# A change to a kernel

A Trainium2 kernel in Tile. Each change is traced through the code before it is run; then its result is given, and at the end why.

## The inputs

From the reference program:

~~~python
D_MODEL = 1024
BATCH = 1
SEQ = 1024
DEPTH = 2
DEC_BATCH = 1
DEC_SEQ = 512
PAST_LEN = 128
N_EVEN = (DEPTH + 1) // 2
N_ODD = DEPTH // 2
BLOCK = 128
ROPE_THETA = 10000.0
EPS = 1e-6
HEAD_DIM = 64
CONV_CH = D_MODEL // 2
CONV_WIDTH = 31
SWA_HEADS = (D_MODEL // 2) // HEAD_DIM
SWA_KV_HEADS = 2
WINDOW = 128
DIFF_HEADS = (D_MODEL // 2) // (2 * HEAD_DIM)
DIFF_WIDTH = DIFF_HEADS * 2 * HEAD_DIM
SSM_INNER = D_MODEL // 2
SSM_HEAD_DIM = 64
SSM_HEADS = SSM_INNER // SSM_HEAD_DIM
SSM_GROUPS = 2
SSM_STATE = 128
SSM_CONV = 5
SSM_CHUNK = 128
SSM_CONV_DIM = SSM_INNER + 2 * SSM_GROUPS * SSM_STATE
EVEN_SPLITS = (2 * CONV_CH, CONV_CH, SWA_HEADS * HEAD_DIM, SWA_KV_HEADS * HEAD_DIM,
               SWA_KV_HEADS * HEAD_DIM, SWA_HEADS * HEAD_DIM)
ODD_SPLITS = (DIFF_WIDTH, DIFF_WIDTH, DIFF_WIDTH, DIFF_WIDTH,
              SSM_INNER, SSM_CONV_DIM, SSM_HEADS, SSM_HEADS)
IN_EVEN = sum(EVEN_SPLITS)
IN_ODD = sum(ODD_SPLITS)
F32 = jnp.float32
~~~

The reference program's inputs, by name, type and shape:

~~~text
x_prompt: float32 [1, 1024, 1024]
x_sample: float32 [1, 512, 1024]
norm_g: float32 [2, 1024]
w_in0: float32 [1, 1024, 2816]
conv_w: float32 [1, 31, 512]
conv_b: float32 [1, 512]
conv_ln_g: float32 [1, 512]
conv_ln_b: float32 [1, 512]
sink: float32 [1, 8]
w_out0: float32 [1, 1024, 1024]
w_in1: float32 [1, 1024, 3600]
lambda_q1: float32 [1, 64]
lambda_k1: float32 [1, 64]
lambda_q2: float32 [1, 64]
lambda_k2: float32 [1, 64]
diff_norm_g: float32 [1, 128]
ssm_conv_w: float32 [1, 5, 1024]
ssm_conv_b: float32 [1, 1024]
dt_bias_f: float32 [1, 8]
dt_bias_b: float32 [1, 8]
a_log_f: float32 [1, 8]
a_log_b: float32 [1, 8]
d_skip: float32 [1, 8]
ssm_norm_g: float32 [1, 512]
w_out1: float32 [1, 1024, 1024]
final_norm_g: float32 [1024]
~~~

## The kernel

This version passes the check below. Parts that the changes do not touch are left out, as marked.

~~~python
import math
from contextlib import ExitStack
import numpy as np
import concourse.bass as bass
import concourse.tile as tile
from concourse import mybir
from concourse._compat import with_exitstack
F32 = mybir.dt.float32
F32R = mybir.dt.float32r
AF = mybir.ActivationFunctionType
ALU = mybir.AluOpType
AX = mybir.AxisListType
PSUM = bass.MemoryType.PSUM
DRAM = bass.MemoryType.DRAM
P = 128
DM = 1024
KT = DM // P
CH = 512
# ... lines 19 to 21 left out
PC_G0, PC_G1, PC_GF, PC_CB, PC_LG, PC_LB = 0, 8, 16, 24, 28, 32
PC_CW = 36
PC_SB = PC_CW + 124
PC_SW = PC_SB + 8
PC_DG = PC_SW + 40
PC_SG = PC_DG + 1
PC_DTB = PC_SG + 4
PC_AL = PC_DTB + 1
NPRM = PC_AL + 1
# ... lines 31 to 42 stand in the diff
@with_exitstack
def trunk_kernel(ctx, tc, x_p, x_s, w0, w1, wdt, wo0, wo1, prm_d, row_d, cos_d, sin_d, cst_d, dlt_d, y_p, y_s):
    nc = tc.nc
    V, S, G, T_ = nc.vector, nc.scalar, nc.gpsimd, nc.tensor
    dma = nc.sync.dma_start
    def pool(name, bufs, **kw):
        return ctx.enter_context(tc.tile_pool(name=name, bufs=bufs, **kw))
    cp = pool("cp", 1)
    wp = pool("wp", 3)
    tp = pool("tp", 2)
    xp = pool("xp", 6)
    dp = pool("dp", 1, space=DRAM)
    pp = pool("pp", 1, space=PSUM)
    cnt = [0]
# ... lines 57 to 63 stand in the diff
        st = ExitStack()
        if name is not None:
            ph["sb"], ph["ps"] = PHASES[name]
            kw = {} if not ph.get("on") else {"reuse_waits": "tile"}
            ph["on"] = True
            ph["sbp"] = st.enter_context(tc.tile_pool(name="s" + name, bufs=1, **kw))
            ph["psp"] = st.enter_context(tc.tile_pool(name="p" + name, bufs=1, space=PSUM, **kw))
        ph["stack"] = st
    def sb(tag, shape, dt=F32):
        if tag in SHARED:
# ... lines 74 to 85 stand in the diff
    def x16():
        return xp.tile([P, KT, CH], F32R, tag="x16", name=nm("x16"))
    def tiny(n, tag, bufs=3):
        return tp.tile([P, n], F32, tag=tag, name=nm(tag), bufs=bufs)
    def const(shape, name, src=None, dt=F32):
        t = cp.tile(list(shape), dt, tag=name, name=name)
        if src is not None:
            dma(out=t, in_=src)
        return t
    def dram(shape, name, dt=F32):
        return dp.tile(list(shape), dt, tag=name, name=name)
    PAIR = (P, 2, CH)
    QUAD = (P, 4, P)
    HEADS = (P, 8, 64)
    prm = const([P, NPRM], "prm", prm_d)
# ... lines 101 to 109 left out
    def xin(g):
        s, c = CHUNKS[g]
        return SQ[s][0].rearrange("(k p) t -> p k t", p=P)[:, :, c * CH:(c + 1) * CH]
    def yout(g):
        s, c = CHUNKS[g]
        return SQ[s][1].rearrange("(k p) t -> p k t", p=P)[:, :, c * CH:(c + 1) * CH]
    def pos(g):
        c = CHUNKS[g][1]
        return slice(c * CH, (c + 1) * CH)
    def tok(g):
        return slice(g * CH, (g + 1) * CH)
    TT = 3 * CH
    NBT = TT // P
    R = NBT * 8
    x1d = dram([P, KT, TT], "x1d")
    x2d = dram([P, KT, TT], "x2d")
    catd = [dram([P, KT, TT], f"cat{i}d") for i in range(2)]
    qd = [dram([4, P, TT], f"q{i}d") for i in range(2)]
    kd = [dram([1 if i == 0 else 4, P, TT], f"k{i}d") for i in range(2)]
    vd = [dram([1 if i == 0 else 4, P, NBT, P], f"v{i}d") for i in range(2)]
# ... lines 130 to 136 stand in the diff
    def rstd_of(ssq, n, scale):
        v = tiny(12, "v")
        V.tensor_scalar(out=v[:, 0:n], in0=ssq, scalar1=scale, scalar2=EPS, op0=ALU.mult, op1=ALU.add)
        r = tiny(12, "r")
        G.tensor_tensor(out=r[:, 0:n], in0=v[:, 0:n], in1=mhalf[:, 0:n], op=ALU.pow)
        return r
    def tok_sum(slabs, n=4):
        acc = pm("ms", (P, 12))[:, 0:n]
        for t in range(n):
            for i, sl in enumerate(slabs):
# ... lines 147 to 163 stand in the diff
                                   in1=bc, op0=ALU.mult, op1=ALU.mult)
    def wide(tag="y6"):
        return sb(tag, (P, 3, CH)) if tag == "y6" else sb("a", (P, 3, CH + 30))[:, :, 0:CH]
    def norm_first(g):
        x, acc = [], None
        for k, n in ((0, 3), (3, 3), (6, 2)):
            t = wide()[:, 0:n, :]
            dma(out=t, in_=xin(g)[:, k:k + n, :])
            sq = wide("a")[:, 0:n, :]
            S.activation(out=sq, in_=t, func=AF.Square)
            if acc is None:
                acc = sq
            else:
                V.tensor_tensor(out=acc[:, 0:n, :], in0=acc[:, 0:n, :], in1=sq, op=ALU.add)
            x += [(t, k, n)]
        V.tensor_tensor(out=acc[:, 0, :], in0=acc[:, 0, :], in1=acc[:, 2, :], op=ALU.add)
        bc = tok_bcast(rstd_of(tok_sum([acc[:, 0, :], acc[:, 1, :]]), 4, 1.0 / DM))
        xh, xl = x16(), x16()
        for t, k, n in x:
            scaled(t, PC_G0, k, bc, n)
            split_into(t, xh[:, k:k + n, :], xl[:, k:k + n, :], G if k == 3 else V)
        return xh, xl
    HK = KT // 2
    def load_w(src, n=P):
        r = []
        for i in range(2):
            raw = sb("wr", (P, HK, P))[:, :, 0:n]
            wh, wl = (wp.tile([P, HK, P], F32R, tag=tg, name=nm(tg))[:, :, 0:n] for tg in ("wh", "wl"))
            dma(out=raw, in_=src[:, HK * i:HK * i + HK, :])
            S.activation(out=wh, in_=raw, func=AF.Copy)
            G.tensor_tensor(out=wl, in0=raw, in1=wh.bitcast(F32), op=ALU.subtract)
            r.append((wh, wl))
        return r
    def proj(w, x, m=P):
        xh, xl = x
        acc = pm("pj")[0:m, :]
        for k in range(KT):
            wh, wl = w[k // HK]
            kk = k % HK
            T_.matmul(acc, wh[:, kk, :], xh[:, k, :], start=(k == 0), stop=False)
            T_.matmul(acc, wh[:, kk, :], xl[:, k, :], start=False, stop=False)
            T_.matmul(acc, wl[:, kk, :], xh[:, k, :], start=False, stop=(k == KT - 1))
        return acc
    phase("A1")
# ... lines 208 to 210 left out
    def load_cs():
        for n, src in (("cos", cos_d), ("sin", sin_d)):
            cs_[n] = sb("cs", (P, 1024))
            dma(out=cs_[n], in_=src)
    load_cs()
    cr = const([P, 3, P], "cr", dt=F32R)
    ngt = sb("fir", (P, 2, P))
    dma(out=ngt, in_=cst_d[:, 5:7, :])
    V.tensor_copy(out=cr[:, 0, :], in_=ident)
    V.tensor_copy(out=cr[:, 1:3, :], in_=ngt)
# ... lines 221 to 223 left out
    V.tensor_scalar(out=cwh[:, :, 0:31], in0=prm[:, PC_CW:PC_CW + 124].rearrange("p (j t) -> p j t", j=4), scalar1=0.5,
                    scalar2=None, op0=ALU.mult)
    cws = const([P, 4, 16], "cws")
    V.tensor_tensor(out=cws, in0=cwh[:, :, 0::2], in1=cwh[:, :, 1::2], op=ALU.add)
    cb2 = const([P, 4], "cb2")
    V.tensor_scalar(out=cb2, in0=prm[:, PC_CB:PC_CB + 4], scalar1=2.0, scalar2=None, op0=ALU.mult)
    dgs = const([P, 1], "dgs")
    V.tensor_scalar(out=dgs, in0=prm[:, PC_DG:PC_DG + 1], scalar1=1.0 - LAM_INIT, scalar2=None, op0=ALU.mult)
    nsink = const([P, 8], "nsink")
    V.tensor_scalar(out=nsink, in0=rows[:, RW_SINK:RW_SINK + 8], scalar1=-1.0, scalar2=None, op0=ALU.mult)
    acoef = const([40, 1], "acoef")
    S.activation(out=acoef, in_=prm[0:40, PC_AL:PC_AL + 1], func=AF.Exp)
    V.tensor_scalar(out=acoef, in0=acoef, scalar1=-1.0, scalar2=None, op0=ALU.mult)
    lt0 = sb("fir", (P, 2, 2, 64))
    dma(out=lt0.rearrange("p a b d -> p (a b d)"), in_=row_d[0, RW_LAM:RW_LAM + 256].partition_broadcast(P))
    lpr = sb("fir", (P, 2, 64))
    V.tensor_tensor(out=lpr, in0=lt0[:, :, 0, :], in1=lt0[:, :, 1, :], op=ALU.mult)
    ls = const([P, 2], "ls")
    V.tensor_reduce(out=ls, in_=lpr, axis=AX.X, op=ALU.add)
    S.activation(out=ls, in_=ls, func=AF.Exp)
# ... lines 244 to 252 stand in the diff
            dma(out=t, in_=dlt_d)
            V.tensor_copy(out=r, in_=t[:, 0:512].rearrange("p (a b) -> p a b", a=4))
            V.tensor_copy(out=l, in_=t[:, 512:768].rearrange("p (a b) -> p a b", a=2))
            rk.append(r)
            lk.append(l)
    xn += [norm_first(1), norm_first(2)]
    def gate(acc, dst):
        t = sb("e2", (P, CH))
        S.activation(out=t, in_=acc, func=AF.Silu)
        dma(out=dst, in_=t)
    def gate2(acc, dst):
        t = sb("e2", (P, CH))
        S.activation(out=t, in_=acc, func=AF.Tanh, scale=0.5)
        V.scalar_tensor_tensor(out=t, in0=t, scalar=1.0, in1=acc, op0=ALU.add, op1=ALU.mult)
        dma(out=dst, in_=t)
    def rope(acc, scale, g, dst):
        cs = pos(g)
        r, rs = sb("e2", (P, CH)), sb("e2", (P, CH))
        S.activation(out=r, in_=acc, func=AF.Copy, scale=scale)
# ... lines 272 to 274 left out
        V.tensor_tensor(out=r, in0=r, in1=cs_["cos"][:, cs], op=ALU.mult)
        G.tensor_tensor(out=rs, in0=rs, in1=cs_["sin"][:, cs], op=ALU.mult)
        V.tensor_tensor(out=r, in0=r, in1=rs, op=ALU.add)
        dma(out=dst[:, tok(g)], in_=r)
    def to_tok(src, n=4):
        pt = pm("tr", (P, n, P))
        for t in range(n):
            T_.transpose(pt[:, t, :], src[:, t * P:(t + 1) * P], ident)
        return pt
    def vproj(acc, g, dst):
        vt = sb("e2", (P, CH))
        S.activation(out=vt, in_=acc, func=AF.Copy)
        pt = to_tok(vt)
        vo = sb("e2", QUAD)
        S.activation(out=vo, in_=pt, func=AF.Copy)
        dma(out=dst[:, 4 * g:4 * g + 4, :], in_=vo)
# ... lines 291 to 293 left out
    def padded(pad):
        a = sb("a", (P, 3, CH + 2 * pad))
        for g, o in ((0, 0), (1, pad + CH), (2, 0), (2, pad + CH)):
            V.memset(a[:, g, o:o + pad], 0.0)
        return a
    def halo(a, pad):
        V.tensor_copy(out=a[:, 0, pad + CH:2 * pad + CH], in_=a[:, 1, pad:2 * pad])
        V.tensor_copy(out=a[:, 1, 0:pad], in_=a[:, 0, CH:CH + pad])
    cv, cvs = [], {}
    def glu_units(j):
        st_ = {}
# ... lines 305 to 313 left out
        return st_, [lambda g=g: one(g) for g in range(3)]
    def conv_units(j, st_):
        def begin():
            a = st_["a"]
            halo(a, 15)
            xs = sb("xs", (P, 3, 271))
            V.tensor_tensor(out=xs, in0=a[:, :, 0::2], in1=a[:, :, 1::2], op=ALU.add)
            st_["xs"] = xs
            f = [sb("fir", (P, 3, n)) for n in (256, 257, 256)]
            st_["f"] = f
            V.tensor_scalar(out=f[0], in0=a[:, :, 1:512:2], scalar1=cwh[:, j, 0:1],
                            scalar2=prm[:, PC_CB + j:PC_CB + j + 1], op0=ALU.mult, op1=ALU.add)
            V.tensor_scalar(out=f[1], in0=a[:, :, 0:513:2], scalar1=cwh[:, j, 1:2], scalar2=None, op0=ALU.mult)
            V.tensor_scalar(out=f[2], in0=xs[:, :, 0:256], scalar1=cws[:, j, 0:1], scalar2=cb2[:, j:j + 1],
                            op0=ALU.mult, op1=ALU.add)
        def taps(s0, s1):
            a, xs, f = st_["a"], st_["xs"], st_["f"]
            for t in range(s0, s1):
                V.scalar_tensor_tensor(out=f[0], in0=a[:, :, 2 * t + 1:2 * t + 512:2], scalar=cwh[:, j, 2 * t:2 * t + 1],
                                       in1=f[0], op0=ALU.mult, op1=ALU.add)
                if t < 15:
                    V.scalar_tensor_tensor(out=f[1], in0=a[:, :, 2 * t:2 * t + 513:2],
                                           scalar=cwh[:, j, 2 * t + 1:2 * t + 2], in1=f[1], op0=ALU.mult, op1=ALU.add)
                V.scalar_tensor_tensor(out=f[2], in0=xs[:, :, t:t + 256], scalar=cws[:, j, t:t + 1],
                                       in1=f[2], op0=ALU.mult, op1=ALU.add)
        def end():
            f = st_["f"]
            y = sb("y6", (P, 3, CH))
            V.tensor_tensor(out=y[:, :, 1::2], in0=f[0], in1=f[1][:, :, 1:257], op=ALU.add)
            V.tensor_tensor(out=f[0], in0=f[0], in1=f[1][:, :, 0:256], op=ALU.add)
            V.tensor_tensor(out=y[:, :, 0::2], in0=f[2], in1=f[0], op=ALU.subtract)
            cv.append(y)
            if j == 1:
                cvs["s"] = wide()
            if j:
                V.tensor_tensor(out=cvs["s"], in0=cv[0] if j == 1 else cvs["s"], in1=y, op=ALU.add)
        return [begin] + [lambda i=i: taps(i, i + 3) for i in range(1, 16, 3)] + [end]
    def spread(r):
        o = wide()
        for g in range(3):
            bc = pm("ms", (P, CH))
            for t in range(4):
                T_.matmul(bc[:, t * P:(t + 1) * P], r[:, 4 * g + t:4 * g + t + 1].to_broadcast([P, P]), ident,
                          start=True, stop=True)
            S.activation(out=o[:, g, :], in_=bc, func=AF.Copy)
        return o
    def conv_ln():
# ... lines 361 to 363 left out
        V.tensor_scalar(out=mu, in0=tok_sum([flat(sm)], 12), scalar1=1.0 / 512, scalar2=None, op0=ALU.mult)
        bc = spread(mu)
        for j in range(4):
            V.tensor_tensor(out=cv[j], in0=cv[j], in1=bc, op=ALU.subtract)
            sq = sm if j == 0 else wide("a")
            S.activation(out=sq, in_=cv[j], func=AF.Square)
            if j:
                V.tensor_tensor(out=sm, in0=sm, in1=sq, op=ALU.add)
        bc = spread(rstd_of(tok_sum([flat(sm)], 12), 12, 1.0 / 512))
        for j in range(4):
            gt = wide("a")
            dma(out=gt, in_=gd[0][:, j, :].rearrange("p (g t) -> p g t", g=3))
            V.tensor_tensor(out=cv[j], in0=cv[j], in1=bc, op=ALU.mult)
            S.activation(out=cv[j], in_=cv[j], func=AF.Silu, scale=prm[:, PC_LG + j:PC_LG + j + 1],
# ... lines 378 to 405 stand in the diff
        t0, T = g0 * CH, ncs * CH
# ... lines 407 to 418 stand in the diff
            q = load_q(CH, lambda d, t: dma(out=d.rearrange("p (j t) -> p j t", j=4),
                                            in_=qd[0][:, 64 * t:64 * t + 64, tq].rearrange("j p t -> p j t")))
            q = q.rearrange("p g (j t) -> p g j t", j=4)
            nmx = tiny(8, "nmx")
            oacc = pm("ms", QUAD)
            for g in range(2):
                hr = slice(64 * g, 64 * g + 64)
                hs = slice(4 * g, 4 * g + 4)
                den = tiny(4, "den")
                prs = []
# ... lines 429 to 435 stand in the diff
                        T_.matmul(o[:, (nk - 1) * P:nk * P], ident_r, neg_hi, start=False, stop=True)
                    mx = nmx[:, 4 * g + j:4 * g + j + 1]
                    V.tensor_reduce(out=mx, in_=o, axis=AX.X, op=ALU.max, negate=True)
                    V.tensor_tensor(out=mx, in0=mx, in1=nsink[:, 4 * g + j:4 * g + j + 1], op=ALU.min)
                    pr = sb("pr", (P, 384))[:, 0:nk * P]
                    S.activation(out=pr, in_=o, func=AF.Exp, bias=mx, accum_out=den[:, j:j + 1])
                    prs.append(pr)
                es = tiny(4, "es")
                V.tensor_tensor(out=es, in0=nmx[:, hs], in1=rows[:, RW_SINK + 4 * g:RW_SINK + 4 * g + 4], op=ALU.add)
                S.activation(out=es, in_=es, func=AF.Exp)
                V.tensor_tensor(out=den, in0=den, in1=es, op=ALU.add)
                V.reciprocal(out=den, in_=den)
                for j in range(4):
                    G.tensor_scalar(out=prs[j], in0=prs[j], scalar1=den[:, j:j + 1], scalar2=1.0, op0=ALU.mult,
                                    op1=ALU.mult)
                for kb in range(nk):
                    pt = pm("tr", QUAD)
                    for j in range(4):
                        T_.transpose(pt[:, j, :], prs[j][:, kb * P:(kb + 1) * P], ident)
                    pT = sb("pT", QUAD)
                    if kb % 2 == 0:
                        S.activation(out=pT, in_=pt, func=AF.Copy)
                    else:
                        V.tensor_copy(out=pT, in_=pt)
                    T_.matmul(oacc[hr], vtok[:, k0 + kb, hr], pT, start=(kb == 0), stop=(kb == nk - 1))
            ot = sb("m2", QUAD)
# ... lines 462 to 483 stand in the diff
            V.tensor_tensor(out=rt, in0=proj(w, st_["c"]), in1=rt, op=ALU.add)
            dma(out=spill[:, j, tok(g)], in_=rt)
            if j == 0:
                S.activation(out=st_["ss"], in_=rt, func=AF.Square)
            else:
# ... lines 489 to 507 stand in the diff
    def xbc(j):
        w = load_w(w1[j])
        a = padded(2)
        for g in GO:
            S.activation(out=a[:, g, 2:2 + CH], in_=proj(w, xn[g]), func=AF.Copy)
        halo(a, 2)
        acc = sb("y6", (P, 3, CH))
        wc = PC_SW + 5 * j
        V.tensor_scalar(out=acc, in0=a[:, :, 0:CH], scalar1=prm[:, wc:wc + 1],
                        scalar2=prm[:, PC_SB + j:PC_SB + j + 1], op0=ALU.mult, op1=ALU.add)
        for t in range(1, 5):
            V.scalar_tensor_tensor(out=acc, in0=a[:, :, t:t + CH],
                                   scalar=prm[:, wc + t:wc + t + 1], in1=acc, op0=ALU.mult, op1=ALU.add)
        S.activation(out=acc, in_=acc, func=AF.Silu)
        if j >= 4:
            dma(out=bcd[:, j - 4, :], in_=acc.rearrange("p g t -> p (g t)"))
        if j < 6:
            for g in range(3):
                pt = to_tok(acc[:, g, :])
                vo = sb("m2", QUAD)
                S.activation(out=vo, in_=pt, func=AF.Copy)
# ... lines 529 to 532 left out
    def dtproj():
        wd = load_w(wdt, 40)
        xb, e, u = (sb("a", (P, 3, CH))[0:40] for _ in range(3))
        for g in GO:
            V.tensor_scalar(out=xb[:, g, :], in0=proj(wd, xn[g], 40), scalar1=prm[0:40, PC_DTB:PC_DTB + 1], scalar2=None,
                            op0=ALU.add)
        V.scalar_tensor_tensor(out=e, in0=xb, scalar=-1.0, in1=xb, op0=ALU.mult, op1=ALU.max)
        S.activation(out=e, in_=e, func=AF.Exp, scale=-1.0)
        V.tensor_scalar(out=u, in0=e, scalar1=1.0, scalar2=None, op0=ALU.add)
        V.scalar_tensor_tensor(out=e, in0=u, scalar=-1.0, in1=e, op0=ALU.add, op1=ALU.subtract)
        S.activation(out=u, in_=u, func=AF.Ln)
        V.tensor_tensor(out=u, in0=u, in1=e, op=ALU.subtract)
        V.scalar_tensor_tensor(out=u, in0=xb, scalar=0.0, in1=u, op0=ALU.max, op1=ALU.add)
        V.tensor_scalar(out=e, in0=u, scalar1=acoef, scalar2=None, op0=ALU.mult)
        for g in range(3):
            for src, dst in ((u, d_t), (e, a_t)):
                pt = pm("tr", (P, 4, 40))
                for t in range(4):
                    T_.transpose(pt[:, t, :], src[:, g, t * P:(t + 1) * P], ident[0:40, 0:40])
                for f in range(2):
                    V.tensor_copy(out=dst[:, f, 4 * g:4 * g + 4, :], in_=pt[:, :, 32 * f:32 * f + 8])
        for f, mats in enumerate(((m_le, m_gt, ones), (m_ge, m_lt, ones))):
            pd = pm("tr", (P, 3, NBT, 8))
            for i, m in enumerate(mats):
                T_.matmul(pd[:, i], m, a_t[:, f], start=True, stop=True)
            S.activation(out=ed[:, f], in_=pd, func=AF.Exp)
        V.tensor_tensor(out=ed[:, :, 1], in0=ed[:, :, 1], in1=d_t, op=ALU.mult)
        for f in range(2):
            pc = pm("tr", (P, 2, P))[0:R]
            T_.matmul(pc[:, 0, :], a_t[:, f], m_le if f == 0 else m_ge, start=True, stop=True)
            T_.transpose(pc[:, 1, :], d_t[:, f].rearrange("p b h -> p (b h)"), ident)
            ac = sb("m2", (P, 2, P))[0:R]
            V.tensor_copy(out=ac[:, 0, :], in_=pc[:, 0, :])
            V.tensor_scalar(out=ac[:, 1, :], in0=pc[:, 1, :], scalar1=1e-37, scalar2=None, op0=ALU.max)
            S.activation(out=ac[:, 1, :], in_=ac[:, 1, :], func=AF.Ln)
            V.tensor_tensor(out=ac[:, 1, :], in0=ac[:, 1, :], in1=ac[:, 0, :], op=ALU.subtract)
            pr = sb("a", (P, 2, 3, P), F32R)[0:R]
            for i in range(3):
                V.tensor_copy(out=pr[:, :, i, :], in_=ac)
                if i < 2:
                    V.tensor_tensor(out=ac, in0=ac, in1=pr[:, :, i, :].bitcast(F32), op=ALU.subtract)
            prf = pr.bitcast(F32)
            for i in range(3):
                dma(out=acd[f, i], in_=prf[:, 0, i, :])
                dma(out=nld[f, :, 4 * i:4 * i + 4, :], in_=prf[:, 1, i, :])
    def bch(a):
        return a.unsqueeze(2).to_broadcast([P, 8, 64])
    def ssd_units(s):
        _, _, g0, ncs = SQ[s]
        b0, NB = g0 * 4, ncs * 4
        st_ = {"prev": None}
        def load_x(b):
            t = sb("x3", (P, 768))
            dma(out=t, in_=xbd[:, b0 + b, :])
            return t
        def state(xb, b, f):
            xd = sb("xd", HEADS)
            G.tensor_tensor(out=xd, in0=xb[:, 0:512].rearrange("p (h d) -> p h d", h=8), in1=bch(ed[:, f, 1, b0 + b, :]),
                            op=ALU.mult)
            acc = pm("ms", HEADS)
            for g in range(2):
                T_.matmul(acc[:, 4 * g:4 * g + 4, :], xb[:, 512 + P * g:512 + P * g + P], xd[:, 4 * g:4 * g + 4, :],
                          start=True, stop=True)
            nx = sb("nx", HEADS)
            if st_["prev"] is None:
                V.tensor_copy(out=nx, in_=acc)
            else:
                V.tensor_tensor(out=nx, in0=st_["prev"], in1=bch(ed[:, f, 2, b0 + b, :]), op=ALU.mult)
                V.tensor_tensor(out=nx, in0=nx, in1=acc, op=ALU.add)
            st_["prev"] = nx
        def back(b):
            if b == NB - 1:
                st_["prev"] = None
            state(load_x(b), b, 1)
            dma(out=pvd[:, b0 + b - 1, :], in_=st_["prev"].rearrange("p h d -> p (h d)"))
        def main(b):
            if b == 0:
                st_["prev"] = None
            xb = load_x(b)
            bc = sb("bc", QUAD)
            dma(out=bc, in_=bcd[:, :, (b0 + b) * P:(b0 + b + 1) * P])
# ... lines 614 to 629 stand in the diff
                S.activation(out=e, in_=sg, func=AF.Exp)
                es.append(e)
            V.tensor_tensor(out=es[0], in0=es[0], in1=es[1], op=ALU.add)
            cb = pm("tr", (P, 2, P))
            for g in range(2):
                T_.matmul(cb[:, g, :], bc[:, g, :], bc[:, 2 + g, :], start=True, stop=True)
            mv = es[0].rearrange("p (g h) l -> p g h l", g=2)
            V.tensor_tensor(out=mv, in0=mv, in1=cb.unsqueeze(2).to_broadcast([P, 2, 4, P]), op=ALU.mult)
            y = sb("y", HEADS)
            G.tensor_tensor(out=y, in0=x8, in1=bch(rows[:, RW_DS:RW_DS + 8]), op=ALU.mult)
            yd = pm("ms", HEADS)
            for h in range(8):
                T_.matmul(yd[:, h, :], es[0][:, h, :], x8[:, h, :], start=True, stop=True)
            V.tensor_tensor(out=y, in0=y, in1=yd, op=ALU.add)
            prevs = [st_["prev"], None]
            if b < NB - 1:
                pb = sb("pb", HEADS)
                dma(out=pb, in_=pvd[:, b0 + b, :].rearrange("p (h d) -> p h d", h=8))
                prevs[1] = pb
            for f in range(2):
                if prevs[f] is None:
                    continue
                yo = pm("ms", HEADS)
                for g in range(2):
                    T_.matmul(yo[:, 4 * g:4 * g + 4, :], bc[:, 2 + g, :], prevs[f][:, 4 * g:4 * g + 4, :],
                              start=True, stop=True)
                t = sb("t", HEADS)
                V.tensor_tensor(out=t, in0=yo, in1=bch(ed[:, f, 0, b0 + b, :]), op=ALU.mult)
                V.tensor_tensor(out=y, in0=y, in1=t, op=ALU.add)
# ... lines 659 to 698 stand in the diff
                st_["o"] = sb("m2", (P, CH))
            q = st_["q"]
            qs = slice((b % 4) * P, (b % 4 + 1) * P)
            nmx, den = tiny(2, "nmx2"), tiny(2, "den2")
            prs = []
            for t in range(2):
                hr = slice(64 * t, 64 * t + 64)
                sct = pm("sc", PAIR)[:, 0:ncs, :]
# ... lines 707 to 713 stand in the diff
                prs.append(pr)
            V.reciprocal(out=den, in_=den)
            V.tensor_tensor(out=den[:, 1:2], in0=den[:, 1:2], in1=nlam, op=ALU.mult)
            G.tensor_scalar(out=prs[1], in0=prs[1], scalar1=den[:, 1:2], scalar2=1.0, op0=ALU.mult, op1=ALU.mult)
            V.scalar_tensor_tensor(out=prs[0], in0=prs[0], scalar=den[:, 0:1], in1=prs[1], op0=ALU.mult, op1=ALU.add)
            oacc = pm("ms", (P, P))
            for kc in range(ncs):
                pt = to_tok(prs[0][:, kc, :])
                pT = sb("pT", QUAD)
                if kc == 0:
                    S.activation(out=pT, in_=pt, func=AF.Copy)
                else:
                    V.tensor_copy(out=pT, in_=pt)
                for i in range(4):
                    kt = 4 * kc + i
                    T_.matmul(oacc, vtok[:, kt, :], pT[:, i, :], start=(kt == 0), stop=(kt == NB - 1))
            S.activation(out=st_["o"][:, qs], in_=oacc, func=AF.Copy)
            if b % 4 == 3:
                o = st_["o"]
                g = g0 + b // 4
                sq = sb("m2", (P, CH))
                S.activation(out=sq, in_=o, func=AF.Square)
                bc = tok_bcast(rstd_of(tok_sum([sq]), 4, 1.0 / P))
                V.scalar_tensor_tensor(out=o, in0=o, scalar=dgs, in1=bc, op0=ALU.mult, op1=ALU.mult)
                dma(out=catd[1][:, h, tok(g)], in_=o)
        return [start] + [lambda b=b: block(b) for b in (range(NB) if cs is None else range(4 * cs, 4 * cs + 4))]
    def merge(a, f):
        na, nf, j = len(a), len(f), 0
        for i, u in enumerate(a):
            u()
            while j < nf and (j + 1) * na <= (i + 1) * nf:
                f[j]()
                j += 1
        for u in f[j:]:
            u()
    def tile_units(i, w, fn, order=(2, 0, 1)):
        st_ = {}
        def one(g):
            if g == order[0]:
                st_["w"] = load_w(w[i])
            fn(proj(st_["w"], xn[g]), g)
        return [lambda g=g: one(g) for g in order]
    N3 = (0, 1, 2)
    def kqv0(i):
        if i == 0:
            return tile_units(8, w0, lambda acc, g: rope(acc, 1.0, g, kd[0][0]), N3)
        if i == 1:
            return tile_units(9, w0, lambda acc, g: vproj(acc, g, vd[0][0]), N3)
        return tile_units(8 + i, w0, lambda acc, g: rope(acc, 0.125, g, qd[0][i - 2]), N3)
    def ag(j):
        return tile_units(18 + j, w0, lambda acc, g: gate(acc, gd[0][:, j, tok(g)]), N3)
    def bg(j):
        return tile_units(14 + j, w0, lambda acc, g: gate2(acc, gd[1][:, j, tok(g)]), N3)
    def run(us):
        for u in us:
            u()
    gl = [glu_units(j) for j in range(4)]
    cu = [conv_units(j, gl[j][0]) for j in range(4)]
    run(gl[0][1])
    merge(gl[1][1] + ag(0), cu[0])
    merge(gl[2][1] + ag(1), cu[1])
    merge(gl[3][1] + ag(2), cu[2])
    merge(ag(3) + kqv0(2) + kqv0(3), cu[3])
    conv_ln()
    run(kqv0(0) + kqv0(1) + kqv0(4) + kqv0(5))
    phase("A2")
    res0 = lambda g, j: xin(g)[:, j, :]
    so = [out_units(wo0, lambda g=g: cat_load(catd[0], gd[1], 4, g), res0, x1d, g) for g in range(3)]
    uS, uP = swa_units(1), swa_units(0)
    merge(uS + uP[:3], bg(0) + bg(1) + bg(2) + bg(3))
    merge(uP[3:6], so[2][1])
    out_norm(so[2][0], x1d, 2, PC_G1, False)
# ... lines 786 to 793 stand in the diff
        xbc(j)
    def kqv1(h):
        return (tile_units(8 + 3 * h, w1, lambda acc, g: rope(acc, 1.0, g, kd[1][h]))
# ... lines 797 to 824 stand in the diff
    n = len(cols) // 128
    a = np.asarray(w)[:, cols].reshape(8, 128, n, 128)
    return np.ascontiguousarray(a.transpose(2, 1, 0, 3))
def _cols(v):
    return np.asarray(v).reshape(-1, 128).T
def _rope_tables():
    inv = (np.float32(1.0) / np.power(np.float32(10000.0), np.arange(0, 64, 2, dtype=np.float32) / np.float32(64)))
    f = np.arange(1024, dtype=np.float32)[:, None] * inv.astype(np.float32)[None, :]
    c, s = np.cos(f.astype(np.float64)).T, np.sin(f.astype(np.float64)).T
# ... lines 834 to 836 left out
def _consts():
# ... lines 838 to 842 left out
    m.append(np.where(c < r, big, np.float32(0)))
    m.append(np.where(c > r, big, np.float32(0)))
# ... lines 845 to 852 left out
def kernel(**inputs):
# ... lines 854 to 872 left out
    wo1 = inp["w_out1"][0]
    prm = np.zeros((128, NPRM), np.float32)
    prm[:, PC_G0:PC_G0 + 8] = _cols(inp["norm_g"][0])
# ... lines 876 to 908 left out
    args = [nc.dram_tensor(k, v.shape, mybir.dt.from_np(v.dtype), kind="ExternalInput").ap() for k, v in arrays.items()]
    for k, n in (("out_p", 1024), ("out_s", 512)):
        args.append(nc.dram_tensor(k, (1024, n), F32, kind="ExternalOutput").ap())
# ... lines 912 to 915 left out
~~~

## The check

Each version is built for the chip and then run in the instruction-level simulator with its race detector on. The run must end, and the outputs must be finite and agree with the reference within bounds. A version can fail by a data race, a semaphore race, a deadlock, NaN or inf, wrong values, a read of memory that it has not written, or a refusal by the build. The simulator fills memory that was never written with NaN and refuses most reads of bytes that still belong to an earlier tile. Tile gives a tile its slot at its first write; tiles of one tag take their slots in the order in which the code first writes them, while other ready work may be reordered; a deadlock over slots is found when the kernel is built.

## Change 1, to the kernel above

~~~diff
--- before.py
+++ after.py
@@ -31,12 +31,12 @@
 RW_SINK, RW_DS, RW_LAM = 0, 8, 16
 NROW = 16 + 256
 PHASES = {
-    "A1": (dict(cs=2, a=2, xs=1, fir=3, y6=6), dict(px=4)),
-    "A2": (dict(k4=3, v4=1, q4=2, raw=2, pr=8, m2=3, pT=3, ss=1, ct=3), dict(s1=3, t2=1)),
-    "B1a": (dict(ct=5, ss=1, m2=4, a=3, y6=2), dict(px=4)),
-    "B1b": (dict(rk=2, lk=2, cs=2, p4=3, x3=2, bc=2, rt=2, xd=2, y=2, t=2, nx=2, pb=2, yc=2), dict(sg=1, px=2)),
-    "B2": (dict(k4=3, v4=1, q4=2, raw=2, pr=4, m2=3, pT=3, ss=1, ct=2), dict(sc=2)),
-    "O1": (dict(m2=4, ct=6, ss=1), dict(px=4)),
+    "A1": (dict(cs=2, a=2, xs=1, fir=3, y6=6), dict(pjx=4)),
+    "A2": (dict(k4=3, v2=1, v4=1, q6=2, raw=2, pr=8, m2=3, pT=3, ss=1, ct=3), dict(s1=3, trx=1)),
+    "B1a": (dict(ct=5, ss=1, m2=4, a=3, y6=2), dict(pjx=4)),
+    "B1b": (dict(rk=4, lk=4, cs=2, p4=4, x3=2, bc=2, rt=2, xd=2, y=2, t=1, nx=2, pb=1, yc=1, zt=1), dict(sg=1, msx=2)),
+    "B2": (dict(k4=4, v2=1, v4=1, q6=2, raw=2, pr=4, m2=2, pT=2, ss=1, ct=2), dict(sc=2)),
+    "O1": (dict(m2=4, ct=8, ss=1), dict(pjx=4)),
 }
 SHARED = dict(wr=3, e2=4, bcs=1)
 BANKS = dict(pj=2, tr=1, ms=1)
@@ -57,7 +57,7 @@
     def nm(s):
         cnt[0] += 1
         return f"{s}_{cnt[0]}"
-    ph = {"n": 0, "t": 0}
+    ph = {}
     def phase(name):
         if "stack" in ph:
             ph["stack"].close()
@@ -74,12 +74,11 @@
             return wp.tile(list(shape), dt, tag=tag, name=nm(tag), bufs=SHARED[tag])
         return ph["sbp"].tile(list(shape), dt, tag=tag, name=nm(tag), bufs=ph["sb"][tag])
     def pm(tag, shape=(P, CH)):
-        if tag == "pj" and "px" in ph["ps"]:
-            n = ph["n"] = (ph["n"] + 1) % (BANKS["pj"] + ph["ps"]["px"])
-            tag = "pj" if n < BANKS["pj"] else "px"
-        if tag == "tr" and "t2" in ph["ps"]:
-            ph["t"] ^= 1
-            tag = ("tr", "t2")[ph["t"]]
+        extra = ph["ps"].get(tag + "x", 0)
+        if extra:
+            n = ph[tag] = (ph.get(tag, -1) + 1) % (BANKS[tag] + extra)
+            if n >= BANKS[tag]:
+                tag += "x"
         if tag in BANKS:
             return pp.tile(list(shape), F32, tag=tag, name=nm(tag), bufs=BANKS[tag])
         return ph["psp"].tile(list(shape), F32, tag=tag, name=nm(tag), bufs=ph["ps"][tag])
@@ -130,7 +129,6 @@
     gd = [dram([P, 4, TT], f"g{i}d") for i in range(4)]
     xbd = dram([P, NBT, 768], "xbd")
     bcd = dram([P, 4, TT], "bcd")
-    ytd = dram([P, 4, TT], "ytd")
     pvd = dram([P, NBT, CH], "pvd")
     acd = dram([2, 3, R, P], "acd")
     nld = dram([2, NBT * 2, 12, P], "nld")
@@ -147,17 +145,23 @@
                 T_.matmul(acc[:, t:t + 1], sl[:, t * P:(t + 1) * P], ones[:, 0:1],
                           start=(i == 0), stop=(i == len(slabs) - 1))
         return acc
-    def tok_bcast(r, n=4):
+    def tok_bcast(r, n=4, copy=True):
         bc = pm("ms", (P, n * P))
         for t in range(n):
             T_.matmul(bc[:, t * P:(t + 1) * P], r[:, t:t + 1].to_broadcast([P, P]), ident,
                       start=True, stop=True)
+        if not copy:
+            return bc
         o = sb("bcs", (P, n * P))
         S.activation(out=o, in_=bc, func=AF.Copy)
         return o
-    def split_into(x, xh, xl, eng):
-        S.activation(out=xh, in_=x, func=AF.Copy)
-        eng.tensor_tensor(out=xl, in0=x, in1=xh.bitcast(F32), op=ALU.subtract)
+    def split_into(x, xh, xl, eng, g=None):
+        if g is None:
+            S.activation(out=xh, in_=x, func=AF.Copy)
+            eng.tensor_tensor(out=xl, in0=x, in1=xh.bitcast(F32), op=ALU.subtract)
+        else:
+            S.activation(out=xh, in_=x, func=AF.Copy, scale=g)
+            V.scalar_tensor_tensor(out=xl, in0=x, scalar=g, in1=xh.bitcast(F32), op0=ALU.mult, op1=ALU.subtract)
     def scaled(x, gcol, k, bc, n=2):
         for i in range(n):
             V.scalar_tensor_tensor(out=x[:, i, :], in0=x[:, i, :], scalar=prm[:, gcol + k + i:gcol + k + i + 1],
@@ -244,9 +248,9 @@
     nlam = const([P, 1], "nlam")
     V.tensor_tensor(out=nlam, in0=ls[:, 1:2], in1=ls[:, 0:1], op=ALU.subtract)
     V.tensor_scalar(out=nlam, in0=nlam, scalar1=-LAM_INIT, scalar2=None, op0=ALU.add)
-    rk, lk = [], []
+    rk, lk, cyc = [], [], {"n": -1}
     def load_rk():
-        for i in range(2):
+        for i in range(4):
             r = sb("rk", (35, 4, P), F32R)
             l = sb("lk", (35, 2, P), F32R)
             t = sb("p4", (P, 768))[0:35]
@@ -378,28 +382,28 @@
                          bias=prm[:, PC_LB + j:PC_LB + j + 1])
             G.tensor_tensor(out=cv[j], in0=cv[j], in1=gt, op=ALU.mult)
             dma(out=catd[0][:, j, :], in_=flat(cv[j]))
-    def load_k(tag, src, t0, T):
-        kk, kl = [], sb(tag, (P, T), F32R)
+    def load_k(src, t0, T):
+        kk = []
         for t in range(2):
-            hr = slice(64 * t, 64 * t + 64)
+            lr = slice(64 - 64 * t, 128 - 64 * t)
             raw = sb("raw", (P, T))
             for a in range(2):
-                dma(out=raw[64 * a:64 * a + 64], in_=src[hr, t0:t0 + T])
-            kt = sb(tag, (P, T), F32R)
+                dma(out=raw[64 * a:64 * a + 64], in_=src[64 * t:64 * t + 64, t0:t0 + T])
+            kt = sb("k4", (P, T), F32R)
             S.activation(out=kt, in_=raw, func=AF.Copy)
-            G.tensor_tensor(out=kl[hr], in0=raw[hr], in1=kt[hr].bitcast(F32), op=ALU.subtract)
+            V.tensor_tensor(out=kt[lr], in0=raw[lr], in1=kt[lr].bitcast(F32), op=ALU.subtract)
             kk.append(kt)
-        return kk, kl
+        return kk
     def load_q(n, srcs):
         raw = sb("raw", (P, 2, n))
         for t in range(2):
             for a in range(2):
                 srcs(raw[64 * a:64 * a + 64, t], t)
-        q = sb("q4", (P, 2, n), F32R)
-        S.activation(out=q, in_=raw, func=AF.Copy)
+        q = sb("q6", (P, 3, n), F32R)
+        S.activation(out=q[:, 0:2], in_=raw, func=AF.Copy)
         for t in range(2):
-            lr = slice(64 - 64 * t, 128 - 64 * t)
-            V.tensor_tensor(out=q[lr, t], in0=raw[lr, t], in1=q[lr, t].bitcast(F32), op=ALU.subtract)
+            hr = slice(64 * t, 64 * t + 64)
+            V.tensor_tensor(out=q[hr, 2], in0=raw[hr, t], in1=q[hr, t].bitcast(F32), op=ALU.subtract)
         return q
     def swa_units(s):
         _, _, g0, ncs = SQ[s]
@@ -407,12 +411,12 @@
         NB = T // P
         st_ = {}
         def start():
-            st_["k"], st_["kl"] = load_k("k4", kd[0][0], t0, T)
-            vt = sb("v4", (P, NB, P))
+            st_["k"] = load_k(kd[0][0], t0, T)
+            vt = sb(f"v{NB // 2}", (P, NB, P))
             dma(out=vt, in_=vd[0][0, :, t0 // P:t0 // P + NB, :])
             st_["v"] = vt
         def block(b):
-            kk, kl, vtok = st_["k"], st_["kl"], st_["v"]
+            kk, vtok = st_["k"], st_["v"]
             k0, k1 = max(b - 1, 0), min(b + 2, NB)
             nk = k1 - k0
             tq = slice(t0 + b * P, t0 + (b + 1) * P)
@@ -429,7 +433,7 @@
                 for j in range(4):
                     o = pm("s1")[:, 0:nk * P]
                     T_.matmul(o, q[:, g, j, :], kk[g][:, k0 * P:k1 * P], start=True, stop=False)
-                    T_.matmul(o, q[hr, g, j, :], kl[hr, k0 * P:k1 * P], start=False, stop=False)
+                    T_.matmul(o, q[hr, 2, j, :], kk[g][hr, k0 * P:k1 * P], start=False, stop=False)
                     if k0 < b:
                         T_.matmul(o[:, 0:P], ident_r, neg_lo, start=False, stop=(k1 == b + 1))
                     if k1 > b + 1:
@@ -462,22 +466,23 @@
             S.activation(out=ot, in_=oacc, func=AF.Copy)
             dma(out=catd[0][:, 4:8, tq], in_=ot)
         return [start] + [lambda b=b: block(b) for b in range(NB)]
-    def cat_load(cat, gts, k0, g):
+    def cat_load(cat, gts, k0, g, gcol=None):
         xh, xl = x16(), x16()
-        for k in range(0, KT, 2):
-            t = sb("ct", PAIR)
-            dma(out=t, in_=cat[:, k:k + 2, tok(g)])
+        for k in range(KT):
+            t = sb("ct", (P, CH))
+            dma(out=t, in_=cat[:, k, tok(g)])
             if 0 <= k - k0 < 4:
-                u = sb("ct", PAIR)
-                dma(out=u, in_=gts[:, k - k0:k - k0 + 2, tok(g)])
+                u = sb("ct", (P, CH))
+                dma(out=u, in_=gts[:, k - k0, tok(g)])
                 V.scalar_tensor_tensor(out=t, in0=t, scalar=0.5, in1=u, op0=ALU.mult, op1=ALU.mult)
-            split_into(t, xh[:, k:k + 2, :], xl[:, k:k + 2, :], V if k % 4 else G)
+            gk = None if gcol is None or k < 4 else prm[:, gcol + k - 4:gcol + k - 3]
+            split_into(t, xh[:, k, :], xl[:, k, :], V if k % 3 else G, gk)
         return xh, xl
     def out_units(wo, load, res, spill, g):
         st_ = {}
+        def begin():
+            st_["c"], st_["ss"] = load(), sb("ss", (P, CH))
         def tile_(j):
-            if j == 0:
-                st_["c"], st_["ss"] = load(), sb("ss", (P, CH))
             w = load_w(wo[j])
             rt = sb("e2", (P, CH))
             dma(out=rt, in_=res(g, j))
@@ -489,19 +494,19 @@
                 sq = sb("m2", (P, CH))
                 S.activation(out=sq, in_=rt, func=AF.Square)
                 V.tensor_tensor(out=st_["ss"], in0=st_["ss"], in1=sq, op=ALU.add)
-        return st_, [lambda j=j: tile_(j) for j in range(KT)]
+        return st_, [begin] + [lambda j=j: tile_(j) for j in range(KT)]
     def out_norm(st_, spill, g, gcol, last):
         bc = tok_bcast(rstd_of(tok_sum([st_["ss"]]), 4, 1.0 / DM))
         if not last:
             xh, xl = x16(), x16()
-        for k in range(0, KT, 2):
-            t = sb("ct", PAIR)
-            dma(out=t, in_=spill[:, k:k + 2, tok(g)])
-            scaled(t, gcol, k, bc)
+        for k in range(KT):
+            t = sb("ct", (P, CH))
+            dma(out=t, in_=spill[:, k, tok(g)])
+            V.scalar_tensor_tensor(out=t, in0=t, scalar=prm[:, gcol + k:gcol + k + 1], in1=bc, op0=ALU.mult, op1=ALU.mult)
             if last:
-                dma(out=yout(g)[:, k:k + 2, :], in_=t)
+                dma(out=yout(g)[:, k, :], in_=t)
             else:
-                split_into(t, xh[:, k:k + 2, :], xl[:, k:k + 2, :], V if k % 4 else G)
+                split_into(t, xh[:, k, :], xl[:, k, :], V if k % 3 else G)
         if not last:
             xn[g] = (xh, xl)
     GO = (2, 0, 1)
@@ -614,16 +619,18 @@
             x8 = xb[:, 0:512].rearrange("p (h d) -> p h d", h=8)
             es = []
             for f in range(2):
-                lt = tp.tile([12, 2, P], F32, tag="lt", name=nm("lt"), bufs=2)
-                dma(out=lt, in_=nld[f, 2 * (b0 + b):2 * (b0 + b) + 2].rearrange("a r l -> r a l"))
-                V.tensor_copy(out=lk[f][0:12], in_=lt)
+                c = cyc["n"] = (cyc["n"] + 1) % 4
                 sg = pm("sg", (P, 8, P))
                 for h in range(2):
                     rt = sb("rt", QUAD)
+                    r = rk[2 * (c % 2) + h]
                     dma(out=rt[32:35], in_=acd[f, :, 8 * (b0 + b) + 4 * h:8 * (b0 + b) + 4 * h + 4, :])
-                    V.tensor_copy(out=rk[h][32:35], in_=rt[32:35])
+                    if h == 0:
+                        dma(out=rt[0:12, 0:2], in_=nld[f, 2 * (b0 + b):2 * (b0 + b) + 2].rearrange("a r l -> r a l"))
+                        V.tensor_copy(out=lk[c][0:12], in_=rt[0:12, 0:2])
+                    V.tensor_copy(out=r[32:35], in_=rt[32:35])
                     o = sg[:, 4 * h:4 * h + 4, :]
-                    T_.matmul(o, lk[f][:, h, :], rk[h], start=True, stop=False)
+                    T_.matmul(o, lk[c][:, h, :], r, start=True, stop=False)
                     T_.matmul(o, ident_r, (neg_lo if f == 0 else neg_hi).unsqueeze(1).to_broadcast([P, 4, P]),
                               start=False, stop=True)
                 e = sb("p4", (P, 8, P))
@@ -659,40 +666,28 @@
             if b < NB - 1:
                 state(xb, b, 0)
             pt = to_tok(y.rearrange("p h d -> p (h d)"))
+            ts = slice((b0 + b) * P, (b0 + b + 1) * P)
+            z = sb("zt", QUAD)
+            dma(out=z, in_=gd[2][:, :, ts])
             yc = sb("yc", QUAD)
-            S.activation(out=yc, in_=pt, func=AF.Copy)
-            dma(out=ytd[:, :, (b0 + b) * P:(b0 + b + 1) * P], in_=yc)
+            V.tensor_tensor(out=yc, in0=pt, in1=z, op=ALU.mult)
+            S.activation(out=z, in_=yc, func=AF.Square)
+            bcp = tok_bcast(rstd_of(tok_sum([z[:, j, :] for j in range(4)], 1), 1, 1.0 / 512), 1, False)
+            V.tensor_tensor(out=yc, in0=yc, in1=bcp.unsqueeze(1).to_broadcast([P, 4, P]), op=ALU.mult)
+            dma(out=catd[1][:, 4:8, ts], in_=yc)
         return [lambda b=b: back(b) for b in range(NB - 1, 0, -1)] + [lambda b=b: main(b) for b in range(NB)]
-    def ssd_gate(g):
-        acc, ys = None, []
-        for i in range(2):
-            y = sb("q4", PAIR)
-            z = sb("raw", PAIR)
-            dma(out=y, in_=ytd[:, 2 * i:2 * i + 2, tok(g)])
-            dma(out=z, in_=gd[2][:, 2 * i:2 * i + 2, tok(g)])
-            V.scalar_tensor_tensor(out=y, in0=y, scalar=0.5, in1=z, op0=ALU.mult, op1=ALU.mult)
-            S.activation(out=z, in_=y, func=AF.Square)
-            if acc is None:
-                acc = z
-            else:
-                V.tensor_tensor(out=acc, in0=acc, in1=z, op=ALU.add)
-            ys.append(y)
-        bc = tok_bcast(rstd_of(tok_sum([acc[:, 0, :], acc[:, 1, :]]), 4, 1.0 / 512))
-        for i in range(2):
-            scaled(ys[i], PC_SG, 2 * i, bc)
-            dma(out=catd[1][:, 4 + 2 * i:6 + 2 * i, tok(g)], in_=ys[i])
     def diff_units(s, h, cs=None):
         _, _, g0, ncs = SQ[s]
         t0, T = g0 * CH, ncs * CH
         NB = T // P
         st_ = {}
         def start():
-            st_["k"], st_["kl"] = load_k("k4", kd[1][h], t0, T)
-            vt = sb("v4", (P, NB, P))
+            st_["k"] = load_k(kd[1][h], t0, T)
+            vt = sb(f"v{NB // 2}", (P, NB, P))
             dma(out=vt, in_=vd[1][h, :, t0 // P:t0 // P + NB, :])
             st_["v"] = vt
         def block(b):
-            kk, kl, vtok = st_["k"], st_["kl"], st_["v"]
+            kk, vtok = st_["k"], st_["v"]
             if b % 4 == 0:
                 st_["q"] = load_q(CH, lambda d, t: dma(out=d, in_=qd[1][h, 64 * t:64 * t + 64,
                                                                          t0 + b * P:t0 + b * P + CH]))
@@ -707,7 +702,7 @@
                 for kc in range(ncs):
                     ks = slice(kc * CH, (kc + 1) * CH)
                     T_.matmul(sct[:, kc, :], q[:, t, qs], kk[t][:, ks], start=True, stop=False)
-                    T_.matmul(sct[:, kc, :], q[hr, t, qs], kl[hr, ks], start=False, stop=True)
+                    T_.matmul(sct[:, kc, :], q[hr, 2, qs], kk[t][hr, ks], start=False, stop=True)
                 V.tensor_reduce(out=nmx[:, t:t + 1], in_=sct, axis=AX.XY, op=ALU.max, negate=True)
                 pr = sb("pr", (P, ncs, CH))
                 S.activation(out=pr, in_=sct, func=AF.Exp, bias=nmx[:, t:t + 1], accum_out=den[:, t:t + 1])
@@ -786,8 +781,9 @@
     merge(uP[6:], so[0][1][:5])
     run(so[0][1][5:])
     phase("B1a")
+    run(so[1][1][:1])
     out_norm(so[0][0], x1d, 0, PC_G1, False)
-    run(so[1][1])
+    run(so[1][1][1:])
     out_norm(so[1][0], x1d, 1, PC_G1, False)
     dtproj()
     for j in range(8):
@@ -797,28 +793,35 @@
                 + tile_units(9 + 3 * h, w1, lambda acc, g: rope(acc, 0.125, g, qd[1][h]))
                 + tile_units(10 + 3 * h, w1, lambda acc, g: vproj(acc, g, vd[1][h])))
     def zg(j):
-        return tile_units(20 + j, w1, lambda acc, g: gate2(acc, gd[2][:, j, tok(g)]))
+        return tile_units(20 + j, w1, lambda acc, g: gate(acc, gd[2][:, j, tok(g)]))
     def cg(h):
         return tile_units(24 + h, w1, lambda acc, g: gate2(acc, gd[3][:, h, tok(g)]))
+    run(zg(0) + zg(1) + zg(2) + zg(3))
     phase("B1b")
     load_cs()
     load_rk()
-    merge(ssd_units(0) + ssd_units(1), kqv1(0) + kqv1(1) + kqv1(2) + kqv1(3))
+    sS, sP = ssd_units(1), ssd_units(0)
+    units = []
+    for i in range(0, 16):
+        units += sP[i:i + 1] + (sS[i // 2:i // 2 + 1] if i % 2 == 0 else [])
+    merge(units, kqv1(0) + kqv1(1) + kqv1(2) + kqv1(3))
     phase("B2")
     res1 = lambda g, j: x1d[:, j, tok(g)]
-    so = [out_units(wo1, lambda g=g: cat_load(catd[1], gd[3], 0, g), res1, x2d, g) for g in range(3)]
-    d0, d1, d2 = [], [], []
+    so = [out_units(wo1, lambda g=g: cat_load(catd[1], gd[3], 0, g, PC_SG), res1, x2d, g) for g in range(3)]
+    dS, dP = [], []
     for h in range(4):
-        d0 += diff_units(1, h)
-        d1 += diff_units(0, h, 0)
-        d2 += diff_units(0, h, 1)
-    merge(d0, zg(0) + zg(1) + zg(2) + zg(3))
-    merge(d1, cg(0) + cg(1) + [lambda: ssd_gate(2)] + cg(2) + [lambda: ssd_gate(0)] + cg(3) + [lambda: ssd_gate(1)])
-    merge(d2, so[2][1] + [lambda: out_norm(so[2][0], x2d, 2, PC_GF, True)] + so[0][1][:5])
-    run(so[0][1][5:])
+        dS += diff_units(1, h)
+        dP += diff_units(0, h)
+    merge(dS, cg(0) + cg(1))
+    merge(dP[:18], cg(2) + cg(3))
+    merge(dP[18:], so[2][1])
+    run(so[0][1][:1])
+    out_norm(so[2][0], x2d, 2, PC_GF, True)
+    run(so[0][1][1:])
     phase("O1")
+    run(so[1][1][:1])
     out_norm(so[0][0], x2d, 0, PC_GF, True)
-    run(so[1][1])
+    run(so[1][1][1:])
     out_norm(so[1][0], x2d, 1, PC_GF, True)
     phase(None)
 def _tiles(w, cols):
~~~

### Trace

1. The hunks, in order.
 - PHASES: retags PSUM extras (`pjx`, `trx`, `msx`). Alters counts: `q4`→`q6`, new `v2` and `zt`, `rk`/`lk` 2→4, `p4` 3→4, `t`, `pb`, `yc` 2→1. `nx=2` stays.
 - `pm`: one general rotation over base tag and tag+"x".
 - `ytd` removed. `tok_bcast` may return its PSUM tile. `split_into` takes a gain column.
 - `load_rk`: four pairs, index `cyc`.
 - `load_k`/`load_q`: the low part of k sits in the other half of `k4`, the low part of q in slab 2 of `q6`; the swa and diff matmuls follow.
 - `cat_load`, `out_units`, `out_norm`: one k per `ct` tile, a separate `begin`.
 - ssd `main`: `nld` rows arrive through `rt`; gating and norm done in place; `ssd_gate` gone.
 - Driver: `zg` uses `gate` and runs in B1a; the two ssd sequences are interleaved; B2 and O1 reordered.

2. PSUM. Base banks are pj 2 + tr 1 + ms 1 = 4. A1, B1a and O1 add 4, giving 8. A2 adds 3+1, giving 8. In B1b `sg` is (P,8,P) fp32 = 4096 B = 2 banks, plus msx 2, giving 8. In B2 `sc` PAIR is 2 banks × 2, giving 8. The Trainium skill's PSUM page gives 8 banks of 2 KiB per partition, so all fit. Rotation of `ms` in B1b: n = 0 → ms, 1 and 2 → msx, then 0 again. The keys of `ph` ("sb", "ps", "on", "sbp", "psp", "stack") do not clash with pj, tr or ms.

3. Is the score arithmetic intact? For t=0, `lr` = 64:128. `kt` is first rounded on all 128 rows, then rows 64:128 become raw − rounded. So kk[0] holds k_hi in 0:64 and k_lo in 64:128. `q[:, 0]` holds q_hi in both halves, so the first matmul gives q_hi·k_hi + q_hi·k_lo. `q[hr, 2]` holds q_lo on 0:64 and meets `kk[g][hr]` = k_hi. For t=1 the halves swap, and the second DMA copy of each raw half supplies the rows. Only `hr` rows of slab 2 are read per g, and both halves are written. The values hold.

4. Does the gating keep its scale? `gate` stores silu(z), where the old `gate2` stored 2·silu(z) and met a 0.5. Now `yc = pt*z` has no 0.5, which agrees. `tok_sum(..., 1)` sums four 128-wide slabs, scale 1/512. `bcp` is read from PSUM by VectorE with `yc` from SBUF, one PSUM input, legal. The `PC_SG` gain moves to `cat_load`: k=4 → column PC_SG+0, k=7 → PC_SG+3. `gd[2]` is written by `run(zg(0) + ... )` before B1b, so its reader has a writer in time.

5. `rk`/`lk`: block 0 takes c=0 for f=0 and c=1 for f=1, the next block 2 and 3, then 0. c=0 uses rk[0], rk[1]; c=1 uses rk[2], rk[3]. `lk[c][0:12]` is written in the h==0 trip before both matmuls that read it. `rt[0:12, 0:2]` and `rt[32:35]` are both filled by DMA before being copied. Nothing unwritten is read.

6. Space. A2: q6 +4096 B, v2 +2048 B, ct −6144 B, net 0. B2: k4 +4096, q6 +4096, v2 +2048, m2 −2048, pT −2048, ct −4096, net +2048 B. B1b: rk +4096, lk +2048, p4 +4096, zt +2048, t, pb and yc −2048 each, net +6144 B, with `lt` (2 × 1024 B) gone from `tp`. Totals need the omitted constants, so no sum is formed.

7. Can the moved `begin` calls block on x16 (6 slots)? In B1a live pairs are xn[2], so[0]'s c and so[1]'s c, which is 6. `out_norm(so[0])` asks for 2 more; so[0]'s c was last read by the projections of A2, coded earlier, so its pair frees. `ss` gets its slot in `tile_(0)`, after the previous `ss` was consumed in code order. No cycle here. The old `ss` is read after its phase pool closed and after `begin` writes new `ct` tiles; with `reuse_waits="tile"` only those on its bytes wait for that read, and `tok_sum` needs none of them.

8. Does the interleaving fit the per-tag slots in B1b? The tags v2 and v4 (`NB // 2`) give NB=4 and NB=8, so sP has 7 backs + 8 mains and sS 3 + 4. `units += sP[i:i+1] + (sS[i // 2:i // 2 + 1] if i % 2 == 0 else [])` yields P back(7), S back(3), P back(6), P back(5), S back(2), and so on. Each sequence has its own `st_["prev"]`, a tile of tag `nx`, 2 slots.

9. By hand:
 - P back(7): prev is None, `V.tensor_copy(out=nx, in_=acc)` first writes nx#1, slot 0. Readers: the `pvd` DMA and, later, P back(6).
 - S back(3): nx#2, slot 1. Readers: its DMA and, later, S back(2).
 - P back(6): `V.tensor_tensor(out=nx, in0=st_["prev"], ...)` is the first write of nx#3 and reads nx#1.
 
 nx#3 needs a slot. Slot 0 is released only after every accessor of nx#1, and this very instruction is one. Slot 1 is released only after S back(2) reads nx#2. That read is the first write of nx#5, which comes after nx#3 and nx#4 in tag order. Neither slot can free.

10. Could a reordering help? Tiles of one tag are first written in code order, so S back(2) cannot overtake P back(6). In the former `ssd_units(0) + ssd_units(1)` only one chain lived: nx#2 took the empty slot while reading nx#1, and nx#3 took nx#1's slot after that read. Two live states plus one being written need three slots; `nx=2` gives two. The cycle holds on every schedule.

11. Weighing: steps 2 to 7 turned up no fault, though SBUF totals remain unformed. Step 9 is certain on printed lines and needs no timing. The forecast is that the build finds a slot deadlock on `nx` in phase B1b, at the third ssd unit.

Verdict before the run: it deadlocks (chance of passing: 3 in 100).

### Result

The version deadlocked.

~~~text
DeadlockException: Deadlock detected!
Tile bc_1514_8694 (needed by I-8695, InstDMACopy from kernel.py::618) is waiting for a slot of tag 'bc' of pool 'sB1b' (bufs=2); all of that tag's slots are held by bc_1445_8398, bc_1479_8557.
Tile zt_1498_8626 (needed by I-8627, InstDMACopy from kernel.py::671) is waiting for a slot of tag 'zt' of pool 'sB1b' (bufs=1); all of that tag's slots are held by zt_1464_8467.
Tile nx_1342_7791 (needed by I-7792, InstTensorTensor from kernel.py::605) is waiting for a slot of tag 'nx' of pool 'sB1b' (bufs=2); all of that tag's slots are held by nx_1319_7651, nx_1332_7709.
Tile x3_1404_8160 (needed by I-8161, InstDMACopy from kernel.py::591) is waiting for a slot of tag 'x3' of pool 'sB1b' (bufs=2); all of that tag's slots are held by x3_1380_8019, x3_1388_8065.
Tile msx_1382_8023 (needed by I-8024, InstMatmult from kernel.py::599) is waiting for a slot of tag 'msx' of pool 'pB1b' (bufs=2); all of that tag's slots are held by msx_1341_7788, msx_1364_7930.
Tile ms_1390_8069 (needed by I-8070, InstMatmult from kernel.py::599) is waiting for a slot of tag 'ms' of pool 'pp' (bufs=1); all of that tag's slots are held by ms_1354_7847.
Tile wh_1579_8963 (needed by I-8966, InstActivation from kernel.py::197) is waiting for a slot of tag 'wh' of pool 'wp' (bufs=3); all of that tag's slots are held by wh_1505_8645, wh_1508_8651, wh_1576_8957.
Tile wr_1720_9577 (needed by I-9580, InstDMACopy from kernel.py::196) is waiting for a slot of tag 'wr' of pool 'wp' (bufs=3); all of that tag's slots are held by wr_1578_8962, wr_1646_9268, wr_1649_9274.
Tile pj_1541_8788 (needed by I-8789, InstMatmult from kernel.py::207) is waiting for a slot of tag 'pj' of pool 'pp' (bufs=2); all of that tag's slots are held by pj_1474_8520, pj_1510_8656.
Tile sg_1586_9008 (needed by I-9014, InstMatmult from kernel.py::633) is waiting for a slot of tag 'sg' of pool 'pB1b' (bufs=1); all of that tag's slots are held by sg_1553_8879.
[cut]
~~~

## Trying a fix

Step 9 found it: `nx_1342`, first written by InstTensorTensor I-7792, waits while `nx_1319` and `nx_1332` hold both slots of `nx` (bufs=2). The shown message is cut; its other lines fit a backlog behind this. The interleaving needs a third slot, which `nx=3` supplies.

~~~diff
--- before.py
+++ after.py
@@ -35,5 +35,5 @@
     "A2": (dict(k4=3, v2=1, v4=1, q6=2, raw=2, pr=8, m2=3, pT=3, ss=1, ct=3), dict(s1=3, trx=1)),
     "B1a": (dict(ct=5, ss=1, m2=4, a=3, y6=2), dict(pjx=4)),
-    "B1b": (dict(rk=4, lk=4, cs=2, p4=4, x3=2, bc=2, rt=2, xd=2, y=2, t=1, nx=2, pb=1, yc=1, zt=1), dict(sg=1, msx=2)),
+    "B1b": (dict(rk=4, lk=4, cs=2, p4=4, x3=2, bc=2, rt=2, xd=2, y=2, t=1, nx=3, pb=1, yc=1, zt=1), dict(sg=1, msx=2)),
     "B2": (dict(k4=4, v2=1, v4=1, q6=2, raw=2, pr=4, m2=2, pT=2, ss=1, ct=2), dict(sc=2)),
     "O1": (dict(m2=4, ct=8, ss=1), dict(pjx=4)),
~~~

Each new state finds a third slot, reads its own predecessor and frees it; the other chain keeps one slot. The other tags of B1b are used up within a unit, except the constant `rk`, `lk` and `cs`. The extra 2048 B raise B1b's phase pool from 71680 to 73728 B, equal to B2's total. The remaining risk is the unformed overall SBUF sum or a fault in B2 or O1 that the deadlock hid; passing is likely. Chance of passing: 83 in 100.

The patched version passed the check.

The pass confirms that three `nx` slots end the deadlock, that 73728 B for B1b's phase pool fits, and that no later fault stops the check; no chip ran it. The patch cures the fault and keeps the interleaving whole. It gives up only 2048 B per partition. No other place shows the same slip. `rk` and `lk` last through the phase but are not constant: each `main` rewrites rows of them by `V.tensor_copy(out=r[32:35], in_=rt[32:35])` and `V.tensor_copy(out=lk[c][0:12], in_=rt[0:12, 0:2])`. The other hunks passed together, so none is proven alone.

## Why change 1 failed

The deciding rule comes from the slot rules given with the check and from when Tile frees a slot: two live states plus one being written need three slots, because a tile's slot is not free before its last reader has run, and first writes of one tag keep code order. Before the change `ssd_units(0) + ssd_units(1)` ran one chain at a time, so `nx=2` sufficed.

On a chip. The build stops while the instructions are being ordered, so no program exists and nothing reaches a chip.

The trace in hindsight. Steps 8 to 10 decided it, and they hold. The recounts hold as well: A2 net 0, B2 +2048 B, B1b +6144 B, and eight PSUM banks in A1, A2, B1a, B1b, B2 and O1. Step 8 takes NB=4 and NB=8 with `SQ` left out, and step 7 rests on what `reuse_waits="tile"` does, which is not printed. The patched version, with only `nx` altered, settles that the SBUF total left open in step 6 fits with 2048 B more in B1b, and that the score, gating and `begin` changes pass the check together. No second fault showed.

To carry over. When two sequences that each carry a state tile from unit to unit are interleaved, count the live tiles of that tag across both, plus the one whose first write reads its predecessor, against the tag's `bufs`.
